# A change to a kernel

A Trainium2 kernel in raw Bass. Each change is traced through the code before it is run; then its result is given, and at the end why.

## The inputs

From the reference program:

~~~python
D_MODEL = 1024
BATCH = 1
SEQ = 512
DEPTH = 1
CTX_LEN = 256
GRID_W = 64
EPS = 1e-6
N_ATTN_HEADS = 8
ATTN_DH = 64
ATTN_DV = 2 * ATTN_DH
ATTN_QK_DIM = N_ATTN_HEADS * 2 * ATTN_DH
ATTN_V_DIM = N_ATTN_HEADS * ATTN_DV
ATTN_SCALE = ATTN_DH ** -0.5
ATTN_QBLOCK = 128
ROPE_THETA = 10000.0
ROPE_AXIS_DIM = ATTN_DH // 2
D_SSD = D_MODEL
SSD_HEADDIM = 64
SSD_HEADS = D_SSD // SSD_HEADDIM
SSD_GROUPS = 4
SSD_HPG = SSD_HEADS // SSD_GROUPS
SSD_STATE = 128
SSD_CONV_W = 3
SSD_CHUNK = 64
XBC_DIM = D_SSD + 2 * SSD_GROUPS * SSD_STATE
IN_SPLITS = (ATTN_QK_DIM, 2 * ATTN_QK_DIM, 2 * ATTN_QK_DIM + ATTN_V_DIM, 2 * ATTN_QK_DIM + ATTN_V_DIM + D_SSD, 2 * ATTN_QK_DIM + ATTN_V_DIM + D_SSD + XBC_DIM, 2 * ATTN_QK_DIM + ATTN_V_DIM + D_SSD + XBC_DIM + 2 * SSD_HEADS)
IN_COLS = IN_SPLITS[-1] + 2 * D_MODEL
N_EXPERTS = 64
EXPERT_FF = 256
SHARED_FF = 256
TOP_K = 8
N_EXPERT_GROUPS = 8
TOPK_GROUPS = 4
ROUTED_SCALE = 2.5
MOE_BLOCK = 128
DEPTH_2 = 2
N_MIXERS = 2
def setup_inputs(seed=0):
    out = dict(first_inputs(seed))
    for name, value in second_inputs(seed + 1).items():
        if name != "x":
            out[name + "_2"] = value
    return out
def setup_inputs(seed=0):
    import zlib
    import numpy as np
    out = dict(_drawn_inputs(seed))
    spreads = {}
    factors = {'lam_k2': 2.834,
     'd_skip': 2.707,
     'attn_norm_2': 2.748,
     'ffn_norm_2': 2.686,
     'a_q_norm_2': 8.0,
     'a_k_norm_2': 8.0,
     'b_gate_bias_f_2': 4.282,
     'b_gate_bias_b_2': 3.745,
     'b_out_norm_2': 6.084}
    for name, (base, spread) in spreads.items():
        noise = np.random.default_rng([zlib.crc32(name.encode()), seed]).standard_normal(out[name].shape)
        drawn = base * np.exp(spread * noise) if base else spread * noise
        out[name] = jnp.asarray(drawn.astype(out[name].dtype))
    for name, factor in factors.items():
        out[name] = (out[name] * factor).astype(out[name].dtype)
    return out
~~~

## The kernel

This version passes the check below. Parts that the changes do not touch are left out, as marked.

~~~python
from contextlib import ExitStack
import concourse.bass as bass
from concourse import mybir
from concourse.alu_op_type import AluOpType as ALU
ACT = mybir.ActivationFunctionType
AX = mybir.AxisListType
F32 = mybir.dt.float32
F32R = mybir.dt.float32r
BF16 = mybir.dt.bfloat16
I32 = mybir.dt.int32
U32 = mybir.dt.uint32
P = 128
D = 1024
KT = D // P
T = 512
TC = 256
TA = T + TC
TT = T // P
AT = TA // P
# ... lines 20 to 22 left out
E_N, E_F = 64, 256
# ... lines 24 to 29 left out
NSLOT = 3
ARENA = 43008
CHW = 2048
CH_ADA = 0
CH_QKV = CH_ADA + 2 * D // 256
CH_MOD = CH_QKV + 12
CH_XBC = CH_MOD + 4 * D // 256
# ... lines 37 to 39 left out
CH_SH = CH_OUT + 4
CH_DIL = CH_SH + 3
# ... lines 42 to 52 left out
VEC = {}
def _cols():
    at = 0
    for name, n in [("cc", 16), ("b_ada", 48), ("g_pre_mix", 8), ("g_post_mix", 8), ("g_pre_ffn", 8),
                    ("g_post_ffn", 8), ("g_subln", 1), ("conv_w", 48), ("conv_b", 16), ("d_skip", 8),
                    ("g_ssd", 8), ("attn_norm", 16), ("ffn_norm", 16), ("a_q_norm", 3), ("a_k_norm", 3),
                    ("b_out_norm", 8), ("lam", 256), ("dt_bias", 32), ("a_log", 32), ("router_bias", 64)]:
        VEC[name] = (at, n)
# ... lines 61 to 84 stand in the diff
    "lin_exp", "lin_gate", "lin_ln", "lin_raw", "lin_z", "lin_zt",
    "ff0_gated", "ff0_prod", "ff1_gated", "ff1_prod", "fn_sq", "fn_acc", "fn_hi", "fn_lo", "fn_ss", "fn_ln", "fn_rs",
# ... lines 87 to 93 left out
def two_blocks(nc, wstream, x_t, ctx_t, vecs, consts, rope_t, gmask_t, dmask_t, iota_t, w_dt, w_router,
               we_gu, we_down, w_z, w_gate_fb, h2, ys, x_saved, out_t, dbg, stop):
    ctx = ExitStack()
    with ctx:
        def sb(name, shape, dt=F32):
            return ctx.enter_context(nc.sbuf_tensor(name, shape, dt))
        made = {}
        def sem(name):
            if name in MOE_SEMS:
                name = BLOCK1_SEMS[6 + MOE_SEMS.index(name)]
            if name in BLOCK2_SEMS:
                name = BLOCK1_SEMS[BLOCK2_SEMS.index(name)]
            if name not in made:
                made[name] = ctx.enter_context(nc.semaphore(name))
            return made[name]
# ... lines 109 to 113 left out
        arena = sb("arena", [P, ARENA])
        arena_r = [nc.alloc_sbuf_tensor_at(f"arena_r{i}", [P, CHW], F32R, offset=arena_at + 4 * CHW * i)
                   for i in range(ARENA // CHW)]
        vec = sb("vec", [P, NVEC])
# ... lines 118 to 124 stand in the diff
        cs = sb("cs", [P, KT, 2])
        gain = sb("gain", [P, 40])
        small = sb("small", [P, 64])
        fold = sb("fold", [P, E_N])
        epst = sb("epst", [P, 1])
        ps = ctx.enter_context(nc.psum_tensor("ps", [P, 8, 512], F32))
        pf = ps[:, :, :].rearrange("p b n -> p (b n)")
        def bank(b, n=512, off=0):
            return pf[:, b * 512 + off:b * 512 + off + n]
        def view(at, *dims):
            n = 1
            for d in dims:
                n *= d
            ap = arena[:, at:at + n]
            if len(dims) == 2:
                return ap.rearrange("p (a b) -> p a b", b=dims[1])
            if len(dims) == 3:
                return ap.rearrange("p (a b c) -> p a b c", b=dims[1], c=dims[2])
            return ap
        def rounded(at, n):
            assert at % CHW + n <= CHW
            return arena_r[at // CHW][:, at % CHW:at % CHW + n]
        def rounded_rows(at, rows):
            return [rounded(at + T * i, T) for i in range(rows)]
        def split(ap, *dims):
            if len(dims) == 2:
                return ap.rearrange("p (a b) -> p a b", b=dims[1])
            return ap.rearrange("p (a b c) -> p a b c", b=dims[1], c=dims[2])
        def v(name, a=0, n=None):
            at, m = VEC[name]
            return vec[:, at + a:at + a + (m if n is None else n)]
        C = {name: cst[:, i, :] for i, name in enumerate(CONSTS)}
        XT = view(0, KT, T)
        HT = view(4096, KT, T)
        R = 8192
# ... lines 160 to 165 left out
        class Link:
            def __init__(self, eng, name):
                self.eng, self.sem, self.n = eng, sem(name), 0
            def __call__(self, ins):
                ins.then_inc(self.sem, 1)
                self.n += 1
                self.eng.wait_ge(self.sem, self.n)
# ... lines 173 to 176 left out
        def chunk_done(ins):
            ins.then_inc(sem("chunk_done"), 1)
        def load_exp_ln(act):
            act.preload_act_table_set("natural_log_exp_and_others")
# ... lines 181 to 190 left out
                act.wait_ge(sem("chunk_done"), c - 1)
# ... lines 192 to 198 left out
        def product(pe, out, c, at, rhs, start, stop, n=P):
# ... lines 200 to 203 left out
        def product3(pe, out, a, b, start, stop):
            pe.matmul(out, a[0], b[0], start=start, stop=False)
            pe.matmul(out, a[0], b[1], start=False, stop=False)
            return pe.matmul(out, a[1], b[0], start=False, stop=stop)
        def weight(c, at, n):
            return [whalf(c, part)[:, at:at + n] for part in range(2)]
        class Halved:
# ... lines 211 to 215 left out
            def high(self, act, i):
                act.activation(self.hi[i], self.src[i], ACT.Copy).then_inc(sem(self.name + "_hi"), 1)
            def low(self, dve, i):
                dve.wait_ge(sem(self.name + "_hi"), i + 1)
                dve.tensor_tensor(self.lo[i], self.src[i], self.hi[i].bitcast(F32),
                                  ALU.subtract).then_inc(sem(self.name + "_lo"), 1)
            def ready(self, pe, i):
                pe.wait_ge(sem(self.name + "_lo"), i + 1)
            def pair(self, i, tokens=slice(None)):
                return self.hi[i][:, tokens], self.lo[i][:, tokens]
            def tile(self, k, t):
# ... lines 227 to 237 stand in the diff
            act.wait_ge(sem("loaded"), 16 * NLOAD)
            act.activation(cs[:, :, :], split(v("cc"), KT, 2), ACT.Silu).then_inc(sem("ada_silu"), 1)
            act.wait_ge(sem("lam_dots"), 1)
            act.activation(small[:, 2:4], small[:, 0:2], ACT.Exp).then_inc(sem("lam_exp"), 1)
            act.wait_ge(sem("chunk_done"), CH_ADA + 8)
            act.activation(ADA_OUT, ADA_ROWS, ACT.Copy).then_inc(sem("ada_rows"), 1)
# ... lines 244 to 262 left out
            dve.tensor_tensor(fold[:, :], C["ident"][:, 0:E_N], C["ident"][:, E_N:P], ALU.add)
# ... lines 264 to 293 left out
        def norm(src, n, dst=None, scale=None, shift=None, residual=None, halves=None, phases4=False):
# ... lines 295 to 329 left out
                pe.matmul(ss, C["ones"], total, start=True, stop=True).then_inc(sem("norm_summed"), 1)
# ... lines 331 to 374 left out
        Q = view(R + 6144, H1, T)
        K = view(R + 10240, H1, TA)
        V = view(R + 16384, AT, D)
        W0 = R + 22528
# ... lines 379 to 393 stand in the diff
                halves_ready(pe, c)
                if ch >= 2:
                    pe.wait_ge(sem("qk_raw"), ch - 1)
                if ch < 8:
                    for j in range(2):
# ... lines 399 to 403 left out
                        if ch >= 4:
                            for k in range(KT):
                                QX.ready(pe, 8 + k)
                                mm = product3(pe, a[:, 1024 + j * 256:1280 + j * 256], weight(c, k * 256 + j * P, P),
                                              QX.pair(8 + k), k == 0, k == KT - 1)
                else:
                    for t in range(AT):
                        for k in range(KT):
# ... lines 412 to 419 stand in the diff
                QX.high(act, k)
            chunk_hi(act, CH_QKV + 1)
            for k in range(KT, 2 * KT):
                QX.high(act, k)
            for ch in range(12):
                a = acc(ch)
# ... lines 426 to 432 stand in the diff
                                       ACT.Copy)
                    act.activation(view(W0 + (ch % 2) * 1024, 1024), a[:, 0:1024], ACT.Copy).then_inc(sem("qk_raw"), 1)
                else:
                    act.activation(V[:, :, (ch - 8) * 256:(ch - 7) * 256], split(a, AT, 256),
                                   ACT.Copy).then_inc(sem("qk_raw"), 1)
                if ch + 2 < 12:
                    chunk_hi(act, CH_QKV + ch + 2)
        def qkv_gpsimd(pool):
            cos = rope[:, 0:1, :].to_broadcast([P, 2, T])
            chunk_lo(pool, CH_QKV)
            chunk_lo(pool, CH_QKV + 1)
            for ch in range(10):
                if ch < 8:
                    pool.wait_ge(sem("qk_raw"), ch + 1)
                    if ch >= 2:
                        pool.wait_ge(sem("qk_out"), ch - 1)
                    pool.tensor_tensor(view(W0 + 2048 + (ch % 2) * 1024, 2, 512), view(W0 + (ch % 2) * 1024, 2, 512),
                                       cos, ALU.mult).then_inc(sem("qk_cos"), 1)
                chunk_lo(pool, CH_QKV + ch + 2)
            pool.wait_ge(sem("chunk_done"), CH_QKV + 12)
            for k in range(KT):
# ... lines 454 to 464 stand in the diff
                dst = Q[:, 2 * ch:2 * ch + 2, :] if ch < 4 else K[:, 2 * (ch - 4):2 * (ch - 4) + 2, TC:TA]
                dve.tensor_tensor(dst, rot, view(W0 + 2048 + (ch % 2) * 1024, 2, 512),
                                  ALU.add).then_inc(sem("qk_out"), 1)
            dve.wait_ge(sem("chunk_done"), CH_QKV + 12)
# ... lines 469 to 516 left out
                pe.matmul(bank(7), C["ones"], view(SQ, 512), start=True, stop=True).then_inc(sem("da_ss"), 1)
# ... lines 518 to 530 left out
        def da_vector(dve):
            def row_max(n):
                s = SC[:, 16 * (n % 2):16 * (n % 2) + 16]
                for c in range(2):
                    dve.wait_ge(sem("da_scores"), 2 * n + c + 1)
                    dve.reduce_max(s[:, c:c + 1], pf[:, 1024 * c:1024 * c + TA], AX.X).then_inc(sem("da_max"), 1)
                    dve.wait_ge(sem("da_max"), 2 * n + c + 1)
                    dve.tensor_scalar(s[:, 2 + c:3 + c], s[:, c:c + 1], -0.125, None,
                                      ALU.mult).then_inc(sem("da_bias"), 1)
# ... lines 540 to 599 left out
        phases.append(dict(tensor=da_tensor, scalar=da_scalar, vector=da_vector))
        XBC = view(R + 6144, 16, TA)
# ... lines 602 to 607 stand in the diff
                a = acc(ch)
                halves_ready(pe, c)
                if ch >= 2:
                    pe.wait_ge(sem("xbc_taps"), ch - 1)
                for j in range(2):
                    for k in range(KT):
                        XX.ready(pe, k)
                        product3(pe, a[:, j * 512:j * 512 + 512], weight(c, k * 256 + j * P, P), XX.pair(k),
                                 k == 0, k == KT - 1)
                    for k in range(KT):
                        XX.ready(pe, 8 + k)
# ... lines 619 to 630 stand in the diff
        def xbc_scalar(act):
            def silu(ch):
# ... lines 633 to 635 left out
            chunk_hi(act, CH_XBC)
            for k in range(KT):
                XX.high(act, k)
# ... lines 639 to 644 stand in the diff
                    chunk_hi(act, CH_XBC + ch + 2)
                for j in range(2):
                    m = 2 * ch + j
                    for first, n, base in SEGS:
                        ins = act.activation(XBC[:, m, first:first + n], part(acc(ch), j, base, n, 0, n), ACT.Identity,
                                             scale=v("conv_w", 16 + m, 1), bias=v("conv_b", m, 1))
# ... lines 651 to 661 stand in the diff
                    for j in range(2):
                        m = 2 * ch + j
                        for first, n, base in SEGS:
                            o = XBC[:, m, first + 1 - lo:first + n - lo]
                            ins = dve.scalar_tensor_tensor(o, part(acc(ch), j, base, n, lo, n - 1 + lo),
                                                           v("conv_w", tap + m, 1), o, ALU.mult, ALU.add)
                    if lo == 0:
# ... lines 669 to 674 stand in the diff
        ACOL = view(S0 + 384, 2, AT, SSD_H)
        TOEND = view(S0 + 576, 2, AT, SSD_H)
        DECAY = view(S0 + 768, 2, AT, SSD_H)
        def flat(ap):
            return ap.rearrange("p a b c -> p (a b c)")
        def dt_vector(dve):
            link = Link(dve, "dt_link")
            tmp = view(S0 + 384, AT, 32)
            dve.wait_ge(sem("dt_raw"), 1)
            link(dve.tensor_tensor(tmp, split(bank(6, 192), AT, 32),
                                   v("dt_bias").unsqueeze(1).to_broadcast([P, AT, 32]), ALU.add))
            dve.scalar_tensor_tensor(view(S0 + 576, AT, 32), tmp, -1.0, tmp, ALU.mult, ALU.min).then_inc(sem("dt_abs"), 1)
            dve.wait_ge(sem("dt_ln"), 1)
            for d in range(2):
                ins = dve.scalar_tensor_tensor(DT[:, d], tmp[:, :, 16 * d:16 * d + 16], 0.0,
                                               view(S0 + 576, AT, 32)[:, :, 16 * d:16 * d + 16], ALU.max, ALU.add)
            link(ins)
            for d in range(2):
                ins = dve.scalar_tensor_tensor(
# ... lines 694 to 702 stand in the diff
            dve.wait_ge(sem("xbc_silu"), 4)
            for j in range(KT):
                dve.tensor_scalar(Y[:, j, :], XBC[:, j, TC:TA], v("d_skip", j, 1), None, ALU.mult)
        def dt_scalar(act):
            link = Link(act, "dt_act_link")
            load_exp_ln(act)
            link(act.activation(v("a_log"), v("a_log"), ACT.Exp))
# ... lines 710 to 715 stand in the diff
        def dt_tensor(pe):
            pe.wait_ge(sem("dta"), 1)
            pe.matmul(bank(6, 96), C["triu"], DTA[:, 0].rearrange("p a b -> p (a b)"), start=True, stop=True)
            pe.matmul(bank(6, 96, 96), C["tril"], DTA[:, 1].rearrange("p a b -> p (a b)"), start=True, stop=True)
            pe.matmul(bank(7, 192), C["ones"], flat(DTA), start=True, stop=True).then_inc(sem("dt_sums"), 1)
        def xbc_all_tensor(pe):
            xbc_tensor(pe)
# ... lines 723 to 732 stand in the diff
        phases.append(dict(gpsimd=xbc_gpsimd, tensor=xbc_all_tensor, scalar=xbc_all_scalar, vector=xbc_all_vector))
        STEPS = [(0, 0), (1, 1), (0, 1), (1, 0), (0, 2), (1, 5), (0, 3), (1, 4), (0, 4), (1, 3), (0, 5), (1, 2)]
# ... lines 735 to 767 left out
                    pe.wait_ge(sem("ssd_btok"), n)
# ... lines 769 to 773 left out
                mm.then_inc(sem("ssd_bturn"), 1)
# ... lines 775 to 784 left out
                pe.wait_ge(sem("ssd_btok"), n + 1)
# ... lines 786 to 834 left out
                act.wait_ge(sem("ssd_bturn"), n + 1)
                if n >= 1:
                    act.wait_ge(sem("ssd_statemm"), n)
                act.activation(BTOK, bank(2), ACT.Copy).then_inc(sem("ssd_btok"), 1)
# ... lines 839 to 929 left out
                act.wait_ge(sem("chunk_done"), CH_Z + g + 1)
# ... lines 931 to 948 left out
        def z_vector(dve):
            def out(g):
                dve.wait_ge(sem("z_rstd"), g + 1)
                for j in range(2):
                    y = Y[:, 2 * g + j, :]
                    ins = dve.scalar_tensor_tensor(y, y, v("g_ssd", 2 * g + j, 1), ZR[g % 2], ALU.mult, ALU.mult)
# ... lines 955 to 967 left out
        MT = view(R + 12288, 1024)
# ... lines 969 to 1004 left out
                act.wait_ge(sem("chunk_done"), c + 1)
# ... lines 1006 to 1018 left out
                act.wait_ge(sem("chunk_done"), CH_OUT + n + 1)
# ... lines 1020 to 1023 left out
        def merge_vector(dve):
            for k in range(KT):
                source_lo(dve, 2, k)
            for q in range(8):
# ... lines 1028 to 1031 left out
                dve.wait_ge(sem("chunk_done"), CH_MERGE + 2 * q + 2)
                dve.wait_ge(sem("merge_gate"), q + 1)
                dst = m if q % 2 == 0 else MT
# ... lines 1035 to 1129 left out
        def rt_tensor(pe):
            for k in range(KT):
                rows = slice(E_N * (k % 2), E_N * (k % 2) + E_N)
# ... lines 1133 to 1162 left out
            pe.matmul(bank(5, MAXBLK)[0:1], BECOL, C["ident"][:, 0:MAXBLK], start=True, stop=True).then_inc(sem("rt_turned"), 1)
# ... lines 1164 to 1180 left out
            act.wait_ge(sem("chunk_done"), CH_SH + 1)
            act.activation(SHID, split(acc(0)[:, 0:1024], 2, T), ACT.Silu).then_inc(sem("sh_silu"), 1)
        def rt_vector(dve):
# ... lines 1184 to 1227 left out
            link(dve.tensor_tensor_scan(INCL, C["ones"][:, 0:E_N], NB, 0.0, ALU.mult, ALU.add))
# ... lines 1229 to 1241 left out
            dst = DST8.rearrange("p a b -> p (a b)")
# ... lines 1243 to 1263 left out
            dve.wait_ge(sem("chunk_done"), CH_SH + 2)
# ... lines 1265 to 1371 left out
                pe.transpose(bank(6 + s, P), C["ident"], C["ident"]).then_inc(sem(f"moe_x_free{s}"), 1)
# ... lines 1373 to 1507 left out
            act.wait_ge(sem("chunk_done"), CH_SH + 3)
# ... lines 1509 to 1514 left out
        def dq(hq, g):
            return view(R + 4096 + 9216 * (hq % 2) + 3072 * g, 2, T)
        def dk(hq, g):
            return view(R + 5120 + 9216 * (hq % 2) + 3072 * g, 2, T)
        def dv(hq, g):
# ... lines 1520 to 1532 stand in the diff
        norm(XT, T, None, lambda k: v("attn_norm", k, 1), halves=DH, phases4=True)
# ... lines 1534 to 1536 left out
        NH, NU_Q = 18, 16
        def dil_half(h):
            return h // NH, h % NH // 6, h % 6 // 2, h % 2
        def dil_norm(h):
            hq, g, s, j = dil_half(h)
            return None if s == 2 else 12 * hq + 4 * g + 2 * s + j
# ... lines 1543 to 1545 left out
        LAST = 3 * NU_Q
        DU = 4 * NU_Q
        def dil_unit(u):
            return u // NU_Q, (u // 4) % 4, u % 4
        def score_bank(u):
# ... lines 1551 to 1556 stand in the diff
                c = CH_DIL + h // 2
                before = dil_norm(h - 1) if h else None
                def between(eighth):
                    if eighth == 1 and before is not None:
# ... lines 1561 to 1568 stand in the diff
                    pe.wait_ge(sem("dil_evac"), h - 1)
                out = bank(5 + h % 2)
# ... lines 1571 to 1585 left out
                if j == 0:
                    mm.then_inc(sem("dil_half"), 1)
                else:
                    chunk_done(mm)
# ... lines 1590 to 1600 stand in the diff
                if u % NU_Q == 0:
                    pe.wait_ge(sem("dil_out"), 12 * hq + 12)
# ... lines 1603 to 1615 stand in the diff
                if u >= 1:
                    pe.wait_ge(sem("dil_turned"), u)
                for t in range(AT):
                    mm = pe.transpose(bank(2, P, t * P), DPB[score_pair(u)][:, t * P:t * P + P], C["ident"])
                mm.then_inc(sem("dil_turn"), 1)
            def values(u):
                hq, hl, r = dil_unit(u)
                pe.wait_ge(sem("dil_turned"), u + 1)
                if u % 8 == 0 and u:
                    pe.wait_ge(sem("dil_o"), u // 8)
# ... lines 1626 to 1630 left out
                mm.then_inc(sem("dil_pv"), 1)
# ... lines 1632 to 1647 left out
        def dil_scalar(act):
            def evacuate(h):
                hq, g, s, j = dil_half(h)
                before, n = dil_norm(h - 1) if h else None, dil_norm(h)
# ... lines 1652 to 1654 left out
                    act.wait_ge(sem("dil_half"), h // 2 + 1)
                else:
                    act.wait_ge(sem("chunk_done"), CH_DIL + h // 2 + 1)
# ... lines 1658 to 1661 left out
                                   ACT.Copy).then_inc(sem("dil_evac"), 1)
                else:
                    if n >= 1:
                        act.wait_ge(sem("dil_qn"), n)
                        act.wait_ge(sem("dil_ss"), n)
                    act.activation(DRAW, bank(5 + h % 2), ACT.Copy)
                    act.activation(DSQ, bank(5 + h % 2), ACT.Square).then_inc(sem("dil_evac"), 1)
            def rstd(n):
                act.wait_ge(sem("dil_ss"), n + 1)
                if n >= 1:
                    act.wait_ge(sem("dil_qn"), n)
                act.activation(DRS, bank(7), ACT.Ln, scale=1.0 / 64, bias=epst[:, :]).then_inc(sem("dil_ln"), 1)
                act.wait_ge(sem("dil_ln"), n + 1)
                act.activation(DRS, DRS, ACT.Exp, scale=-0.5).then_inc(sem("dil_rstd"), 1)
            def turned(u):
                act.wait_ge(sem("dil_turn"), u + 1)
                if u >= 1:
                    act.wait_ge(sem("dil_pv"), u if u <= LAST else u - 1)
                act.activation(DPT[score_pair(u)].rearrange("p a b -> p (a b)"), bank(2, TA),
                               ACT.Copy).then_inc(sem("dil_turned"), 1)
            def exponent(u):
                s = SC[:, 4 * (u % 2):4 * (u % 2) + 4]
# ... lines 1684 to 1690 stand in the diff
            for h in range(NH):
                evacuate(h)
            for u in range(LAST):
# ... lines 1694 to 1706 left out
        def dil_gpsimd(pool):
# ... lines 1708 to 1712 left out
                    pool.wait_ge(sem("dil_qn"), n + 1)
                    if n >= 1:
                        pool.wait_ge(sem("dil_out"), n)
                    pool.tensor_tensor(DCO, DQN, rope[:, 0, :], ALU.mult).then_inc(sem("dil_cos"), 1)
                if h % 2 == 1 and h // 2 + 2 < 36:
                    chunk_lo(pool, CH_DIL + h // 2 + 2)
            pool.wait_ge(sem("chunk_done"), CH_DIL + 36)
            pool.dma_start(XT, x_saved).then_inc(sem("dil_loaded"), 16)
            chunk_lo(pool, CH_DILO)
            chunk_lo(pool, CH_DILO + 1)
            pool.wait_ge(sem("dil_loaded"), 80)
        def dil_vector(dve):
            def rotated(h):
                hq, g, s, j = dil_half(h)
# ... lines 1727 to 1747 stand in the diff
                dve.reciprocal(s[:, 3:4], s[:, 2:3]).then_inc(sem("dil_recip"), 1)
                dve.wait_ge(sem("dil_recip"), u + 1)
                dve.tensor_scalar(DPB[score_pair(u)], DPB[score_pair(u)], s[:, 3:4], None, ALU.mult).then_inc(sem("dil_prob"), 1)
            def output(q):
                dve.wait_ge(sem("dil_pv"), 8 * q + 8)
                dve.tensor_copy(OD[:, q, :].rearrange("p (u r) -> p r u", r=4),
                                split(bank(4), 4, P)).then_inc(sem("dil_o"), 1)
            for h in range(1, NH):
# ... lines 1756 to 1762 stand in the diff
                for h in dil_share(u):
# ... lines 1764 to 1773 stand in the diff
            output(DU // 8 - 1)
        phases.append(dict(tensor=dil_tensor, scalar=dil_scalar, vector=dil_vector, gpsimd=dil_gpsimd))
# ... lines 1776 to 1779 left out
        RCOL = small[:, 40:44]
        class Scaled:
# ... lines 1782 to 1807 left out
            def pair(self, pe, k):
                pe.wait_ge(sem("fn_lo"), 8 * self.m + k + 1)
            def sums(self, pe, at):
                pe.wait_ge(sem("fn_acc"), 7 * self.m + 7)
                pe.matmul(at, C["ones"], SQ_SUM, start=True, stop=True).then_inc(sem("fn_ss"), 1)
# ... lines 1813 to 1819 left out
        def project_out(name, base, at, hi_at):
            src = view(at, KT, T)
# ... lines 1822 to 1851 left out
                    dve.wait_ge(sem("chunk_done"), base + n + 1)
# ... lines 1853 to 1943 left out
                        dve.wait_ge(sem("chunk_done"), first + n + 1)
# ... lines 1945 to 1958 left out
                            dve.wait_ge(sem("chunk_done"), first + tiles + b // 16 + 1)
# ... lines 1960 to 1973 left out
        LQ = view(R, GH, T)
        LK = view(R + 2048, GH, T)
# ... lines 1976 to 2024 left out
        def lin_scalar(act):
# ... lines 2026 to 2032 left out
            for n in range(8):
                act.wait_ge(sem("chunk_done"), CH_GLA + n + 1)
# ... lines 2035 to 2044 left out
                if n >= 4:
                    for t in range(TT):
                        ins = act.activation(LV[:, t, (n - 4) * 256:(n - 3) * 256], acc2(n)[:, t * 256:t * 256 + 256], ACT.Copy,
                                             scale=RCOL[:, t:t + 1])
# ... lines 2049 to 2052 left out
        def lin_vector(dve):
            la = LA.rearrange("p a b c -> p (a b c)")
            def evacuate(n):
                dve.wait_ge(sem("chunk_done"), CH_GLA + n + 1)
                dst = (LQ, LK)[n // 2][:, 2 * (n % 2):2 * (n % 2) + 2, :]
# ... lines 2058 to 2062 left out
            for d in range(2):
                ins = dve.tensor_tensor(ZT[32 * d:32 * d + 16, :], pf[32 * d:32 * d + 16, 3072:3584], RS[32 * d:32 * d + 16, :],
# ... lines 2065 to 2126 left out
        def gla_tensor(pe):
            for h in range(GH):
# ... lines 2129 to 2149 left out
                for x, (d, i) in enumerate(KVS):
                    n = len(KVS) * h + x
                    c = ORDER[d][i]
                    rows = slice(64 * (c % 2), 64 * (c % 2) + 64)
# ... lines 2154 to 2170 left out
        def gla_vector(dve):
# ... lines 2172 to 2177 left out
            for h in range(GH):
                for d in range(2):
                    i = 2 * h + d
                    last = bank(d)[:, 63:T:64] if d == 0 else bank(d)[:, 0:T:64]
# ... lines 2182 to 2200 left out
                for odd in range(2):
                    rows = slice(64 * odd, 64 * odd + 64)
                    ins = dve.tensor_tensor(AMS[rows, :, 64 * odd:64 * odd + 64], AM[0][rows], AM[1][rows], ALU.add)
# ... lines 2204 to 2301 left out
                dve.wait_ge(sem("chunk_done"), CH_GLAR + g + 1)
# ... lines 2303 to 2354 left out
        def run(eng, name):
            for n, stage in enumerate(phases[:stop]):
# ... lines 2357 to 2359 left out
                if n == BLOCK1_STAGES - 1:
# ... lines 2361 to 2363 left out
                        eng.drain().then_inc(sem("semaphores_cleared"), 1)
                    eng.wait_ge(sem("semaphores_cleared"), 1)
        block = ctx.enter_context(nc.Block())
        @block.sync
        def _(sp):
            ada_sync(sp)
            for c in range(CH_END if stop is None else LIMIT):
                if c == CH_SH + 3:
                    moe_sync(sp)
                last = c - NSLOT
                if last in SPLIT and run_of(last) in LO_APART:
# ... lines 2375 to 2381 stand in the diff
                    sp.dma_start(out_t[:, k, :], XT[:, k, :]).then_inc(sem("out"), 16)
                sp.wait_ge(sem("out"), 16 * KT)
            else:
                sp.wait_ge(sem("stage_ended"), 4 * len(phases[:stop]))
                sp.dma_start(dbg, arena[:, :]).then_inc(sem("out"), 16)
                sp.dma_start(out_t, arena[:, 0:4096].rearrange("p (k t) -> p k t", t=T)).then_inc(sem("out"), 16)
                sp.wait_ge(sem("out"), 32)
# ... lines 2389 to 2400 left out
def program(nc, a, out_t, dbg=None, stop=None):
# ... lines 2402 to 2404 left out
    two_blocks(nc, a["wstream"], a["x_t"], a["ctx_t"], a["vecs"], a["consts"], a["rope_t"], a["gmask_t"],
               a["dmask_t"], a["iota_t"], a["w_dt"], a["w_router"], a["we_gu"], a["we_down"], a["w_z"],
               a["w_gate_fb"], h2, ys, x_saved, out_t, dbg, stop)
# ... lines 2408 to 2425 stand in the diff
    inv2 = np.float32(10000.0) ** (-np.arange(32, dtype=np.float32) / np.float32(32))
    phased = np.arange(T).reshape(P, 4).T.reshape(-1)
    ang2 = t[phased][:, None] * inv2[None, :]
    s, q = i[:, None] % 64, np.arange(64)[None, :]
    gmask = np.stack([s <= q, s > q], axis=1).astype(np.uint32)
    big = np.float32(-1e30)
# ... lines 2432 to 2438 stand in the diff
    import numpy as np
# ... lines 2440 to 2448 left out
    def ffn(gu, down):
        gu, out, t0 = chunks(gate_up(gu)), [], 0
        for n in FF_PARTS:
            b = down[t0 * P:(t0 + n) * P].reshape(n, P, 2, 4, P)
            first, last = b[:, :, 0].transpose(0, 2, 1, 3), b[:, :, 1].transpose(2, 0, 1, 3)
# ... lines 2454 to 2489 left out
    consts, rope1, rope2, gmask, dmask = _tables(np)
# ... lines 2491 to 2493 left out
    arrays = {
        "wstream": wstream, "x_t": feat(g["x"][0]), "ctx_t": feat(g["ctx"][0]), "vecs": vecs, "consts": consts,
        "rope_t": np.stack([rope1, rope2]), "gmask_t": gmask, "dmask_t": dmask.astype(ml_dtypes.bfloat16),
        "iota_t": np.concatenate([row(np.concatenate([np.tril(np.ones((8, 8)), -1).reshape(-1), np.arange(P),
                                                      P * np.arange(MAXBLK + 2)])),
                                  1 + np.arange(P)[:, None] + P * np.arange(TT).repeat(8) + T * np.tile(np.arange(8), TT),
# ... lines 2500 to 2517 left out
~~~

## The check

Each version is built for the chip and then run in the instruction-level simulator with its race detector on. The run must end, and the outputs must be finite and agree with the reference within bounds. A version can fail by a data race, a semaphore race, a deadlock, NaN or inf, wrong values, a read of memory that it has not written, or a refusal by the build. The simulator fills memory that was never written with NaN and refuses most reads of bytes that still belong to an earlier tile.

## Change 1, to the kernel above

~~~diff
--- before.py
+++ after.py
@@ -61,24 +61,24 @@
         at += n
     return at
 NVEC = _cols()
-CONSTS = ["ident", "ones", "rot", "pair", "triu", "tril", "triu_strict", "gtriu", "gtril"]
+CONSTS = ["ident", "ones", "pair", "triu", "tril", "triu_strict", "gtriu", "gtril"]
 BLOCK1_SEMS = (
     "qkv_hi", "qkv_lo", "xbc_hi", "xbc_lo", "source_hi", "source_lo",
     "mod", "mod_turned", "ada_rows", "ada_turned", "ada_silu", "lam_exp", "lam_dots", "da_bias", "da_diff", "da_exp", "da_head", "da_ln", "da_max", "da_norm", "da_recip", "da_rstd",
     "da_scores", "da_sq", "da_ss", "da_turn", "da_turned", "da_values", "dt_abs", "dt_diff", "dt_ln",
-    "dt_raw", "dt_sums", "dta", "qk_cos", "qk_out", "qk_raw", "qk_rot", "qk_sin", "ssd_btok", "ssd_bturn",
+    "dt_raw", "dt_sums", "dta", "qk_cos", "qk_out", "qk_raw", "qk_sin", "ssd_btok", "ssd_bturn",
     "ssd_cb", "ssd_cbmm", "ssd_ce", "ssd_decay", "ssd_decayed", "ssd_erow", "ssd_exp", "ssd_rows", "ssd_seg",
     "ssd_state", "ssd_statemm", "ssd_sub", "ssd_tridta", "ssd_xdt", "ssd_xturn", "ssd_xw", "ssd_y", "ssd_ymm",
     "xbc_mid", "xbc_silu", "xbc_taps", "z_gated", "z_ln",
     "z_out", "z_rstd", "z_silu", "z_sq", "z_sums", "merge_gate", "merge_prod", "merge_sum", "mix_out",
     "h2_turn", "h2_tok", "rt_halves", "rt_folded", "rt_logits", "rt_scores", "rt_mask", "rt_pos", "rt_blocks",
     "sh_silu", "rt_experts", "rt_turned", "rt_hot", "rt_listed", "rt_rows", "rt_link", "ada_link", "dt_link", "xbc_link",
-    "dt_act_link",
+    "dt_act_link", "wdt_hi", "wdt_lo", "dt_rows", "dt_rows_out", "dt_sum_link",
 )
 BLOCK2_SEMS = (
     "dil_proj", "dil_proj_hi", "dil_proj_lo", "gla_proj", "gla_proj_hi", "gla_proj_lo",
-    "dil_bias", "dil_cos", "dil_evac", "dil_exp", "dil_half", "dil_ln", "dil_max", "dil_o", "dil_out", "dil_prob",
-    "dil_pv", "dil_qn", "dil_recip", "dil_rot", "dil_rstd", "dil_scores", "dil_sin", "dil_ss", "dil_turn",
+    "dil_bias", "dil_cos", "dil_evac", "dil_exp", "dil_half", "dil_ln", "dil_o", "dil_out", "dil_prob",
+    "dil_pv", "dil_qn", "dil_recip", "dil_rstd", "dil_scores", "dil_sin", "dil_ss", "dil_turn",
     "dil_turned", "gla_attn", "gla_b", "gla_diff", "gla_eb", "gla_ekend", "gla_enb", "gla_k", "gla_kend",
     "gla_kturn", "gla_kturned", "gla_kv", "gla_last", "gla_masked", "gla_o", "gla_omm", "gla_q", "gla_state", "gla_summed",
     "gla_zeroed", "lg_ln", "lg_out", "lg_rstd", "lg_silu", "lg_sq", "lg_sums", "lin_abs", "lin_evac",
@@ -118,7 +118,6 @@
         cst = sb("cst", [P, len(CONSTS), P])
         rope = sb("rope", [P, 2, T])
         gmask = sb("gmask", [P, 2, 64], U32)
-        identb = sb("identb", [P, P], BF16)
         wdt = sb("wdt", [P, KT, 32])
         wrt = sb("wrt", [P, KT, E_N])
         mod = sb("mod", [P, 48, 2])
@@ -227,11 +226,11 @@
                 return self.pair(8 + k, slice(t * P, t * P + P)) if t < 2 else self.pair(k, slice((t - 2) * P, (t - 1) * P))
             def rebuild(self, eng, i):
                 return eng.tensor_tensor(self.src[i], self.hi[i].bitcast(F32), self.lo[i].bitcast(F32), ALU.add)
-        NLOAD = 9
+        NLOAD = 8
         def ada_sync(sp):
             for dst, src in ((vec[:, :], vecs), (cst[:, :, :], consts), (XT, x_t), (view(R, KT, TC), ctx_t),
                              (rope[:, :, :], rope_t[0]), (gmask[:, :, :], gmask_t),
-                             (identb[:, :], dmask_t[:, 2304:2432]), (wdt[:, :, :], w_dt),
+                             (wdt[:, :, :], w_dt),
                              (wrt[:, :, :], w_router)):
                 sp.dma_start(dst, src).then_inc(sem("loaded"), 16)
         def ada_scalar(act):
@@ -379,15 +378,16 @@
         def acc(n):
             return pf[:, (n % 2) * 1536:(n % 2) * 1536 + 1536]
         QX = Halved("qkv", R + 2048, R + 30720)
+        def swap_halves(sp, dst, src, done):
+            for to in range(0, P, 32):
+                at = to + 32 if to % 64 == 0 else to - 32
+                sp.dma_start(dst[to:to + 32, :], src[at:at + 32, :]).then_inc(sem(done), 16)
+        def qk_swap(sp, ch):
+            sp.wait_ge(sem("qk_raw"), ch + 1)
+            if ch >= 2:
+                sp.wait_ge(sem("qk_out"), ch - 1)
+            swap_halves(sp, view(R + 32768 + (ch % 2) * 1024, 1024), view(W0 + (ch % 2) * 1024, 1024), f"qk_swapped{ch % 2}")
         def qkv_tensor(pe):
-            def rotate(ch):
-                pe.wait_ge(sem("qk_raw"), ch + 1)
-                if ch >= 1:
-                    pe.wait_ge(sem("qk_out"), ch)
-                for j in range(2):
-                    mm = pe.matmul(bank(6 + j), C["rot"], view(W0 + (ch % 2) * 1024 + j * 512, 512),
-                                   start=True, stop=True)
-                mm.then_inc(sem("qk_rot"), 1)
             for ch in range(12):
                 c = CH_QKV + ch
                 a = acc(ch)
@@ -412,8 +412,6 @@
                             mm = product3(pe, a[:, t * 256:t * 256 + 256], QX.tile(k, t), weight(c, k * 256, 256),
                                           k == 0, k == KT - 1)
                 chunk_done(mm)
-                if 1 <= ch < 9:
-                    rotate(ch - 1)
         def qkv_scalar(act):
             chunk_hi(act, CH_QKV)
             for k in range(KT):
@@ -426,7 +424,7 @@
                 act.wait_ge(sem("chunk_done"), CH_QKV + ch + 1)
                 if ch < 8:
                     if ch >= 2:
-                        act.wait_ge(sem("qk_rot"), ch - 1)
+                        act.wait_ge(sem(f"qk_swapped{ch % 2}"), 64 * (ch // 2))
                         act.wait_ge(sem("qk_cos"), ch - 1)
                     if ch >= 4:
                         act.activation(K[:, 2 * (ch - 4):2 * (ch - 4) + 2, 0:TC], split(a[:, 1024:1536], 2, 256),
@@ -454,11 +452,11 @@
                 QX.rebuild(pool, 8 + k)
         def qkv_vector(dve):
             sin = rope[:, 1:2, :].to_broadcast([P, 2, T])
-            rot = split(pf[:, 3072:4096], 2, 512)
             for i in range(2 * KT):
                 QX.low(dve, i)
             for ch in range(8):
-                dve.wait_ge(sem("qk_rot"), ch + 1)
+                rot = view(R + 32768 + (ch % 2) * 1024, 2, 512)
+                dve.wait_ge(sem(f"qk_swapped{ch % 2}"), 64 * (ch // 2 + 1))
                 dve.tensor_tensor(rot, rot, sin, ALU.mult).then_inc(sem("qk_sin"), 1)
                 dve.wait_ge(sem("qk_cos"), ch + 1)
                 dve.wait_ge(sem("qk_sin"), ch + 1)
@@ -602,6 +600,21 @@
         Y = view(R + 18432, KT, T)
         SEGS = ((0, TC, 1024), (TC, T, 0))
         XX = Halved("xbc", R + 18432, R + 22528)
+        WDT = [rounded(R + 28672 + KT * 32 * part, KT * 32) for part in range(2)]
+        DT_ROWS = view(R + 30720, TA)[0:32, :]
+        def dt_products(pe):
+            pe.wait_ge(sem("wdt_lo"), 1)
+            for k in range(KT):
+                w = [half[:, 32 * k:32 * k + 32] for half in WDT]
+                product3(pe, bank(6)[0:32, :], w, XX.pair(k), k == 0, k == KT - 1)
+                mm = product3(pe, bank(7, TC)[0:32, :], w, XX.pair(8 + k), k == 0, k == KT - 1)
+            mm.then_inc(sem("dt_rows"), 1)
+        def dt_turn(pe):
+            pe.wait_ge(sem("dt_rows_out"), 1)
+            for t in range(AT):
+                mm = pe.matmul(bank(6, 32, t * 32), DT_ROWS[:, t * P:t * P + P], C["ident"][0:32, 0:32],
+                               start=True, stop=True)
+            mm.then_inc(sem("dt_raw"), 1)
         def xbc_tensor(pe):
             for ch in range(8):
                 c = CH_XBC + ch
@@ -619,12 +632,10 @@
                         mm = product3(pe, a[:, 1024 + j * 256:1280 + j * 256], weight(c, k * 256 + j * P, P),
                                       XX.pair(8 + k), k == 0, k == KT - 1)
                 chunk_done(mm)
-            for t in range(AT):
-                for k in range(KT):
-                    for i, half in enumerate(XX.tile(k, t)):
-                        mm = pe.matmul(bank(6, 32, t * 32), half.bitcast(F32), wdt[:, k, :],
-                                       start=(k == 0 and i == 0), stop=(k == KT - 1 and i == 1))
-            mm.then_inc(sem("dt_raw"), 1)
+                if ch == 5:
+                    dt_products(pe)
+                if ch == 6:
+                    dt_turn(pe)
         def part(a, j, base, n, lo, hi):
             at = base + j * n
             return a[:, at + lo:at + hi]
@@ -639,6 +650,7 @@
             chunk_hi(act, CH_XBC + 1)
             for k in range(KT, 2 * KT):
                 XX.high(act, k)
+            act.activation(WDT[0], wdt[:, :, :].rearrange("p a b -> p (a b)"), ACT.Copy).then_inc(sem("wdt_hi"), 1)
             for ch in range(8):
                 act.wait_ge(sem("chunk_done"), CH_XBC + ch + 1)
                 if ch + 2 < 8:
@@ -651,11 +663,20 @@
                 ins.then_inc(sem("xbc_mid"), 1)
                 if ch:
                     silu(ch - 1)
+                if ch == 5:
+                    act.wait_ge(sem("dt_rows"), 1)
+                    act.activation(DT_ROWS[:, TC:TA], bank(6)[0:32, :], ACT.Copy)
+                    act.activation(DT_ROWS[:, 0:TC], bank(7, TC)[0:32, :], ACT.Copy).then_inc(sem("dt_rows_out"), 1)
+                if ch == 6:
+                    dt_scalar(act)
             silu(7)
         def xbc_vector(dve):
             link = Link(dve, "xbc_link")
             for i in range(2 * KT):
                 XX.low(dve, i)
+            dve.wait_ge(sem("wdt_hi"), 1)
+            dve.tensor_tensor(WDT[1], wdt[:, :, :].rearrange("p a b -> p (a b)"), WDT[0].bitcast(F32),
+                              ALU.subtract).then_inc(sem("wdt_lo"), 1)
             for ch in range(8):
                 dve.wait_ge(sem("xbc_mid"), ch + 1)
                 for lo, tap in ((0, 0), (1, 32)):
@@ -669,6 +690,8 @@
                         link(ins)
                     else:
                         ins.then_inc(sem("xbc_taps"), 1)
+                if ch == 6:
+                    dt_vector(dve)
         S0 = R + 22528 + 7168
         DT = view(S0, 2, AT, SSD_H)
         DTA = view(S0 + 192, 2, AT, SSD_H)
@@ -694,9 +717,12 @@
                     DTA[:, d], DT[:, d], -1.0,
                     v("a_log", 16 * d, 16).unsqueeze(1).to_broadcast([P, AT, 16]), ALU.mult, ALU.mult)
             ins.then_inc(sem("dta"), 1)
+        def dt_sums_vector(dve):
+            link = Link(dve, "dt_sum_link")
             dve.wait_ge(sem("dt_sums"), 1)
             link(dve.tensor_copy(flat(ACOL), bank(6, 192)))
             dve.tensor_tensor(flat(TOEND), bank(7, 192), flat(ACOL), ALU.subtract).then_inc(sem("dt_diff"), 1)
+            dve.wait_ge(sem("chunk_done"), CH_XBC + 8)
             for k in range(KT):
                 ins = XX.rebuild(dve, k)
             link(ins)
@@ -710,6 +736,8 @@
             act.wait_ge(sem("dt_abs"), 1)
             link(act.activation(flat(TOEND), flat(TOEND), ACT.Exp))
             act.activation(flat(TOEND), flat(TOEND), ACT.Ln, bias=1.0).then_inc(sem("dt_ln"), 1)
+        def dt_sums_scalar(act):
+            load_exp_ln(act)
             act.wait_ge(sem("dt_diff"), 1)
             act.activation(flat(TOEND), flat(TOEND), ACT.Exp)
             act.activation(flat(DECAY), bank(7, 192), ACT.Exp)
@@ -723,10 +751,10 @@
             dt_tensor(pe)
         def xbc_all_scalar(act):
             xbc_scalar(act)
-            dt_scalar(act)
+            dt_sums_scalar(act)
         def xbc_all_vector(dve):
             xbc_vector(dve)
-            dt_vector(dve)
+            dt_sums_vector(dve)
         def xbc_gpsimd(pool):
             for c in range(CH_XBC, CH_XBC + 8):
                 chunk_lo(pool, c)
@@ -1520,13 +1548,14 @@
             return view(R + 6144 + 9216 * (hq % 2) + 3072 * g, TT, 256)
         DH = (rounded_rows(R + 22528, KT), rounded_rows(4096, KT))
         DRAW, DQN, DCO, DSQ, DRS = (view(R + 26624 + 512 * b, T) for b in range(5))
-        dmask = view(R + 29184, 1152).bitcast(BF16)
-        DPB = [view(R + 30336, TA), view(R + 4096, TA)]
-        DPT = [view(R + 31104, AT, P), view(R + 4096 + TA, AT, P)]
+        DSW = view(R + 32256, T)
+        dmask = split(view(R + 29184, 1536).bitcast(BF16), 4, TA)
+        DPB = [view(R + 30720, TA), view(R + 4096, TA)]
+        DPT = [view(R + 31488, AT, P), view(R + 4096 + TA, AT, P)]
         WZ = wrt[:, :, :].rearrange("p a b -> p (a b)")[:, 0:KT * 48]
         def dil_load_gpsimd(pool):
             pool.dma_start(rope[:, :, :], rope_t[1]).then_inc(sem("dil_loaded"), 16)
-            pool.dma_start(dmask, dmask_t[:, 0:2304]).then_inc(sem("dil_loaded"), 16)
+            pool.dma_start(dmask, dmask_t).then_inc(sem("dil_loaded"), 16)
             pool.dma_start(WZ, w_z).then_inc(sem("dil_loaded"), 16)
             pool.dma_start(x_saved, XT).then_inc(sem("dil_loaded"), 16)
             pool.wait_ge(sem("dil_loaded"), 64)
@@ -1551,6 +1580,11 @@
             return 5 * score_pair(u)
         def score_pair(u):
             return 1 if u >= LAST and u % 2 else 0
+        def dil_swap(sp, h):
+            n = dil_norm(h)
+            if n is not None:
+                sp.wait_ge(sem("dil_qn"), n + 1)
+                swap_halves(sp, DSW, DQN, "dil_swapped")
         def dil_tensor(pe):
             def project(h, aside=None):
                 hq, g, s, j = dil_half(h)
@@ -1561,8 +1595,6 @@
                         pair_sums(before, h - 1)
                     if eighth == 2 and aside is not None:
                         aside()
-                    if eighth == 6 and before is not None:
-                        rotate(before)
                 if j == 0:
                     halves_ready(pe, c)
                 if h >= 2:
@@ -1590,11 +1622,8 @@
             def pair_sums(n, h):
                 pe.wait_ge(sem("dil_evac"), h + 1)
                 if n >= 1:
-                    pe.wait_ge(sem("dil_out"), n)
+                    pe.wait_ge(sem("dil_ln"), n)
                 pe.matmul(bank(7), C["pair"], DSQ, start=True, stop=True).then_inc(sem("dil_ss"), 1)
-            def rotate(n):
-                pe.wait_ge(sem("dil_qn"), n + 1)
-                pe.matmul(bank(7), C["rot"], DQN, start=True, stop=True).then_inc(sem("dil_rot"), 1)
             def scores(u):
                 hq, hl, r = dil_unit(u)
                 rows, j, b = slice(64 * (hl % 2), 64 * (hl % 2) + 64), hl // 2, score_bank(u)
@@ -1603,13 +1632,10 @@
                     pe.wait_ge(sem("dil_evac"), NH * hq + NH)
                 if u >= 1:
                     pe.wait_ge(sem("dil_exp"), u if u <= LAST else u - 1)
-                pe.matmul(bank(b), identb[:, :], dmask[:, 512 * r:512 * r + 512], start=True, stop=False)
-                pe.matmul(bank(b), dq(hq, 0)[rows, j, r * P:r * P + P], dk(hq, 0)[rows, j, :], start=False, stop=True)
+                pe.matmul(bank(b), dq(hq, 0)[rows, j, r * P:r * P + P], dk(hq, 0)[rows, j, :], start=True, stop=True)
                 for g in (1, 2):
-                    o = bank(b + 1, P, P * (g - 1))
-                    pe.matmul(o, identb[:, :], dmask[:, 1920 + P * g:2048 + P * g], start=True, stop=False)
-                    mm = pe.matmul(o, dq(hq, g)[rows, j, r * P:r * P + P], dk(hq, g)[rows, j, r * P:r * P + P],
-                                   start=False, stop=True)
+                    mm = pe.matmul(bank(b + 1, P, P * (g - 1)), dq(hq, g)[rows, j, r * P:r * P + P],
+                                   dk(hq, g)[rows, j, r * P:r * P + P], start=True, stop=True)
                 mm.then_inc(sem("dil_scores"), 1)
             def turn(u):
                 pe.wait_ge(sem("dil_prob"), u + 1)
@@ -1684,7 +1710,7 @@
                 act.wait_ge(sem("dil_bias"), u + 1)
                 if u >= 1:
                     act.wait_ge(sem("dil_turn"), u if u <= LAST else u - 1)
-                act.activation(DPB[score_pair(u)], bank(score_bank(u), TA), ACT.Exp, scale=0.125,
+                act.activation(DPB[score_pair(u)], bank(score_bank(u), TA), ACT.Exp, scale=-1.0,
                                bias=s[:, 1:2], accum_out=s[:, 2:3]).then_inc(sem("dil_exp"), 1)
             chunk_hi(act, CH_DIL)
             chunk_hi(act, CH_DIL + 1)
@@ -1727,21 +1753,20 @@
                 n = dil_norm(h)
                 dve.wait_ge(sem("dil_rstd"), n + 1)
                 if n >= 1:
-                    dve.wait_ge(sem("dil_rot"), n)
                     dve.wait_ge(sem("dil_cos"), n)
                 dve.scalar_tensor_tensor(DQN, DRAW, v(("a_q_norm", "a_k_norm")[s], g, 1), DRS,
                                          ALU.mult, ALU.mult).then_inc(sem("dil_qn"), 1)
-                dve.wait_ge(sem("dil_rot"), n + 1)
-                dve.tensor_tensor(bank(7), bank(7), rope[:, 1, :], ALU.mult).then_inc(sem("dil_sin"), 1)
+                dve.wait_ge(sem("dil_swapped"), 64 * (n + 1))
+                dve.tensor_tensor(DSW, DSW, rope[:, 1, :], ALU.mult).then_inc(sem("dil_sin"), 1)
                 dve.wait_ge(sem("dil_sin"), n + 1)
                 dve.wait_ge(sem("dil_cos"), n + 1)
-                dve.tensor_tensor((dq, dk)[s](hq, g)[:, j, :], bank(7), DCO, ALU.add).then_inc(sem("dil_out"), 1)
-            def row_max(u):
+                dve.tensor_tensor((dq, dk)[s](hq, g)[:, j, :], DSW, DCO, ALU.add).then_inc(sem("dil_out"), 1)
+            def masked_max(u):
                 s = SC[:, 4 * (u % 2):4 * (u % 2) + 4]
+                a = bank(score_bank(u), TA)
                 dve.wait_ge(sem("dil_scores"), u + 1)
-                dve.reduce_max(s[:, 0:1], bank(score_bank(u), TA), AX.X).then_inc(sem("dil_max"), 1)
-                dve.wait_ge(sem("dil_max"), u + 1)
-                dve.tensor_scalar(s[:, 1:2], s[:, 0:1], -0.125, None, ALU.mult).then_inc(sem("dil_bias"), 1)
+                dve.tensor_tensor_reduce(a, a, dmask[:, u % 4, :], -0.125, 3e38, ALU.add, ALU.min,
+                                         s[:, 1:2]).then_inc(sem("dil_bias"), 1)
             def probs(u):
                 s = SC[:, 4 * (u % 2):4 * (u % 2) + 4]
                 dve.wait_ge(sem("dil_exp"), u + 1)
@@ -1756,7 +1781,7 @@
                 if dil_norm(h - 1) is not None:
                     rotated(h - 1)
             for u in range(LAST):
-                row_max(u)
+                masked_max(u)
                 probs(u)
                 if u % 8 == 0 and u:
                     output(u // 8 - 1)
@@ -1764,10 +1789,10 @@
                     if dil_norm(h - 1) is not None:
                         rotated(h - 1)
             output(LAST // 8 - 1)
-            row_max(LAST)
+            masked_max(LAST)
             for u in range(LAST, DU):
                 if u + 1 < DU:
-                    row_max(u + 1)
+                    masked_max(u + 1)
                 probs(u)
                 if u % 8 == 0 and u > LAST:
                     output(u // 8 - 1)
@@ -2375,7 +2400,16 @@
                     sp.wait_ge(sem("chunk_lo"), SPLIT.index(last) + 1)
                 elif last >= 0:
                     sp.wait_ge(sem("chunk_done"), last + 1)
+                if last == CH_DIL - 1:
+                    sp.wait_ge(sem("semaphores_cleared"), 1)
+                if last == CH_DIL:
+                    dil_swap(sp, 0)
                 sp.dma_start(ring[:, c % NSLOT, :], wstream[c]).then_inc(sem(f"slot{c % NSLOT}_full"), 16)
+                if CH_QKV <= last < CH_QKV + 8:
+                    qk_swap(sp, last - CH_QKV)
+                if CH_DIL <= last < CH_DIL + 35:
+                    dil_swap(sp, 2 * (last - CH_DIL) + 1)
+                    dil_swap(sp, 2 * (last - CH_DIL) + 2)
             if stop is None:
                 for k in range(KT):
                     ff1_ready(sp, k)
@@ -2408,18 +2442,14 @@
 def _tables(np):
     i = np.arange(P)
     eye = np.eye(P)
-    rot = np.zeros((P, P))
-    for h in range(2):
-        for j in range(32):
-            rot[64 * h + 32 + j, 64 * h + j] = -1.0
-            rot[64 * h + j, 64 * h + 32 + j] = 1.0
     pair = (i[:, None] // 64 == i[None, :] // 64) * 1.0
     triu = (i[:, None] <= i[None, :]) * 1.0
-    mats = [eye, np.ones((P, P)), rot, pair, triu, triu.T, triu - eye, triu * pair / 16.0, triu.T * pair / 16.0]
+    mats = [eye, np.ones((P, P)), pair, triu, triu.T, triu - eye, triu * pair / 16.0, triu.T * pair / 16.0]
     consts = np.stack(mats, axis=1).astype(np.float32)
     def cs(ang):
         ang = np.concatenate([ang, ang, ang, ang], axis=-1)
-        return np.stack([np.cos(ang).T, np.sin(ang).T], axis=1).astype(np.float32)
+        sign = np.where(np.arange(P) % 64 < 32, -1.0, 1.0)[:, None]
+        return np.stack([np.cos(ang).T, sign * np.sin(ang).T], axis=1).astype(np.float32)
     t = np.arange(T, dtype=np.float32)
     inv1 = np.float32(10000.0) ** (-np.arange(0, 32, 2, dtype=np.float32) / np.float32(32))
     ang1 = np.concatenate([np.floor(t / 64)[:, None] * inv1, (t % 64)[:, None] * inv1], axis=-1)
@@ -2432,7 +2462,7 @@
     m0 = [np.where(np.abs(phased[None, :] - (4 * i + r)[:, None]) <= 64, 0, big) for r in range(4)]
     m1 = np.where(np.abs(i[None, :] - i[:, None]) <= 64, 0, big)
     m2 = np.where((i[None, :] - i[:, None]) % 4 == 0, 0, big)
-    dmask = np.concatenate(m0 + [m1, m2, eye], axis=1)
+    dmask = np.concatenate([m for r in range(4) for m in (m0[r], m1, m2)], axis=1)
     return consts, cs(ang1), cs(ang2), gmask, dmask
 def kernel(**inputs):
     import ml_dtypes
~~~

### Trace

1. Inventory of the diff, in order.
   - `CONSTS` loses `rot`. `BLOCK1_SEMS` loses `qk_rot` and gains `wdt_hi`, `wdt_lo`, `dt_rows`, `dt_rows_out`, `dt_sum_link`. `BLOCK2_SEMS` loses `dil_max` and `dil_rot`.
   - `identb` and its load go; `NLOAD` is 8.
   - QKV: rotation by matmul into banks 6-7 becomes four DMAs into `R + 32768`, on `qk_swapped0/1`.
   - XBC: dt is computed as rows in banks 6 and 7 after ch 5, turned after ch 6, with `dt_scalar` and `dt_vector` moved inside the loops.
   - Dilated attention: `DSW` at `R + 32256`, a wider `dmask`, moved `DPB` and `DPT`, `dil_swap`, and `tensor_tensor_reduce` for mask and maximum.
   - The sync loop gains swaps and a wait on `semaphores_cleared`; `_tables` gets signed sines and a 3072-column mask.

2. Loads. The remaining destinations are vec, cst, XT, ctx, rope, gmask, wdt, wrt: eight, so `16 * NLOAD` = 128 is reached. `mats` has eight entries and so has `CONSTS`, in the same order.

3. Rotation values. The old `rot` gave out[j] = -q[32+j] and out[32+j] = q[j]. `swap_halves` reads 32 for to=0, 0 for to=32, 96 for 64, 64 for 96. The sign is -1 where `p % 64 < 32`. The products match.

4. QKV space and order. R = 8192, so `R + 32768` = 40960, and two buffers of 1024 end at 43008 = `ARENA`, in bounds. The `Halved` body is left out, so the exact end of the half at `R + 30720` is unseen; a ctx half of 8*256 = 2048 would end at 32768.
   - ch 0 and 1: the swap waits `qk_raw` 1 and 2. ch 2 also waits `qk_out` 1, so buffer 0 has been read.
   - ACT overwrites W0 buffer 0 at ch 2 after `qk_swapped0` >= 64 and `qk_cos` 1. At ch 7 it needs `qk_swapped1` >= 192, the swaps of 1, 3 and 5.
   - DVE at ch 7 waits 64*4 = 256 on semaphore 1: swaps 1, 3, 5, 7.
   - Could increments of two swaps mix on one semaphore? Swap ch+2 waits `qk_out` of ch, which follows DVE's wait for the full count of swap ch. They cannot.

5. Can the sync queue block QKV? The swap of ch follows the issue of chunk ch+3. `qk_raw` ch+1 needs chunk ch and swap ch-2, both already issued. `qk_out` needs `qk_cos`, from the Pool loop, which needs chunks no later than ch+1. Progress holds through ch 7.

6. dt rows. `WDT` at 36864 is a multiple of 2048, so two parts of 256 pass the assert in `rounded`. ACT writes the high part and DVE the low after `wdt_hi`; PE waits `wdt_lo`. `product3` gives [32, 512] in bank 6 and [32, 256] in bank 7, while `acc` uses banks 0-5. ACT waits `dt_rows`, raised by the last matmul; PE matmuls complete in program order, as the Trainium skill's TensorE page says, so bank 6 is complete too.
   - `dt_turn` overwrites bank 6 only after `dt_rows_out`. Its six matmuls take K = 32 and write 32 disjoint columns each. Columns 0:256 of `DT_ROWS` are ctx, as in the old `tile` order.
   - `DT_ROWS` starts at R+30720. `DECAY` ends at R+29696+960 = R+30656. They are disjoint. Where the chunk halves lie is left out.

7. Deadlock around ch 6? ACT sits in `dt_scalar` waiting `dt_abs`. DVE has received `xbc_mid` 7, finishes the taps and waits `dt_raw`. PE completes chunk 6 and waits `dt_rows_out`, which ACT issued at ch 5. DVE then waits `dt_ln`, from ACT. The ring of waits opens, and `xbc_mid` 8 follows.

8. Split of `dt_vector`. A second `Link` on `dt_link` would start at n = 0 against a nonzero count; `dt_sum_link` is a new name, so its first wait is sound. The removed protection of `rebuild`, which came with `dt_raw` being last, is replaced by `chunk_done` CH_XBC+8. PE's dt products precede that point. `dt_sums_scalar` reloads the exp/ln set after the last Silu. The Silu calls after the earlier preload need their own set; the ScalarE page says the back end places a load before each activation needing one.

9. Bank 7 in the dilated phase. `pair_sums(n)` now waits `dil_ln` n instead of `dil_out` n. Its remaining reader is the Ln of n-1, which raises `dil_ln` n. DVE no longer touches bank 7, so this closes.

10. `DSW` and `DQN`. The swap waits only `dil_qn` n+1, without `dil_out` n. Is the old `DSW` still being read? The `dil_out` instruction of n-1 stands ahead of the `dil_qn` instruction of n on DVE, whose queue is strict FIFO. The printed code rests elsewhere on a last DVE instruction's increment covering earlier ones (`xbc_taps`). `DQN` is rewritten only after DVE has passed `dil_swapped` 64*n and `dil_cos` n, closing the DMA's and Pool's reads.

11. Sync order in block 2. `dil_qn` is an aliased semaphore, so a stale count could release a swap early. The wait on `semaphores_cleared` at `last == CH_DIL - 1` precedes the first swap. Swap 0 needs project(1), in chunk CH_DIL. Swap 2 needs the pair sum in project(3), chunk CH_DIL+1, loaded. For last = CH_DIL+k, swap 2k+2 needs chunk k+1, also loaded. The final k = 34 reaches h = 70; h = 71 has s = 2 and no norm. Norms run 0..47 in h order, so the 64*(n+1) counts fit.

12. Mask and maximum. With product form (a + mask) * -0.125 reduced by min from 3e38, `s[:,1:2]` = -0.125*max. Exp with scale -1.0 gives exp(0.125x - 0.125max). Masked entries give -1.25e29, exp 0. The Trainium skill does not state this instruction's argument order. One input is PSUM, the other SBUF, and the output is fp32, all permitted. ACT reads after `dil_bias`; PE rewrites after `dil_exp`. Row r holds 512+128+128 = 768 columns, and `u % 4` is r.

13. Space. `dmask` covers R+29184..30720, `DPB` to 31488, `DPT` to 32256, `DSW` to 32768. They do not overlap. The DMA of `dmask` has a [P, 4, 768] destination and a [P, 3072] source, with equal elements. Whether the builder accepts unlike ranks is not settled by the printed lines.

14. Weighing. No printed line shows a certain fault. The riskiest new access is the DMA write to `DSW`, closed by `sp.wait_ge(sem("dil_qn"), n + 1)` behind DVE's in-order stream. The remaining doubt lies in the mask DMA's shapes and in unseen arena neighbours. A pass is forecast.

Verdict before the run: it passes the check (chance of passing: 75 in 100).

### Result

The version passed the check.

## Why change 1 passed

A near version failed with a semaphore race:

~~~text
SemaphoreRace: SP (I-113) increments semaphore 106:qk_swapped from 64 to 80 and is not ordered after DVE (I-18516)'s wait for it >= 64, which can be met by SP (I-106) (incremented it to 16), SP (I-107) (incremented it to 32), SP (I-108) (incremented it to 48), SP (I-109) (incremented it to 64) and also by SP (I-107) (incremented it to 32), SP (I-108) (incremented it to 48), SP (I-109) (incremented it to 64) and this update: on hardware the wait may pass after either.
~~~

From that version to this one:

~~~diff
--- before.py
+++ after.py
@@ -387,5 +387,5 @@
             if ch >= 2:
                 sp.wait_ge(sem("qk_out"), ch - 1)
-            swap_halves(sp, view(R + 32768 + (ch % 2) * 1024, 1024), view(W0 + (ch % 2) * 1024, 1024), "qk_swapped")
+            swap_halves(sp, view(R + 32768 + (ch % 2) * 1024, 1024), view(W0 + (ch % 2) * 1024, 1024), f"qk_swapped{ch % 2}")
         def qkv_tensor(pe):
             for ch in range(12):
@@ -425,5 +425,5 @@
                 if ch < 8:
                     if ch >= 2:
-                        act.wait_ge(sem("qk_swapped"), 64 * (ch - 1))
+                        act.wait_ge(sem(f"qk_swapped{ch % 2}"), 64 * (ch // 2))
                         act.wait_ge(sem("qk_cos"), ch - 1)
                     if ch >= 4:
@@ -457,5 +457,5 @@
             for ch in range(8):
                 rot = view(R + 32768 + (ch % 2) * 1024, 2, 512)
-                dve.wait_ge(sem("qk_swapped"), 64 * (ch + 1))
+                dve.wait_ge(sem(f"qk_swapped{ch % 2}"), 64 * (ch // 2 + 1))
                 dve.tensor_tensor(rot, rot, sin, ALU.mult).then_inc(sem("qk_sin"), 1)
                 dve.wait_ge(sem("qk_cos"), ch + 1)
@@ -2401,6 +2401,7 @@
                 elif last >= 0:
                     sp.wait_ge(sem("chunk_done"), last + 1)
+                if last == CH_DIL - 1:
+                    sp.wait_ge(sem("semaphores_cleared"), 1)
                 if last == CH_DIL:
-                    sp.wait_ge(sem("semaphores_cleared"), 1)
                     dil_swap(sp, 0)
                 sp.dma_start(ring[:, c % NSLOT, :], wstream[c]).then_inc(sem(f"slot{c % NSLOT}_full"), 16)
~~~

The easiest place to break is the DMA count behind the QKV half swap. Each `swap_halves` issues four DMAs of 16, and the swap of ch 1 needs only `qk_raw` 2, so it can be in flight with the swap of ch 0. In the near version both counted on `qk_swapped`. The message shows DVE's wait for 64 met either by I-106 to I-109, or by three of those plus I-113, likely the first DMA of the next swap. 64 then does not prove that swap 0 has landed.

Here `f"qk_swapped{ch % 2}"` separates neighbouring swaps. Swaps on one semaphore are two chunks apart, and the later is held by `sp.wait_ge(sem("qk_out"), ch - 1)`. That count comes after DVE's wait for swap ch-2. ACT's wait is closed too: at ch it waits for `64 * (ch // 2)` before raising the `qk_raw` that swap ch needs. DVE's last wait on semaphore 1 is 256, for swaps 1, 3, 5 and 7.

The deciding rule, no increment of a later update may meet a wait meant for an earlier one, comes from the message. The DMA page agrees: with two DMAs in flight on one semaphore, the later one's increments can meet the earlier one's wait, so each in-flight slot needs its own semaphore.

On a chip. No chip run of this version is shown, and a pass in the simulator leaves that open.

The trace in hindsight. The forecast was right. Step 4 decided it: it asked whether increments of two swaps could mix and closed this with `qk_out`. That closes DVE's wait, and ACT's wait on the same semaphores too, since the increments it counts are made by then; `qk_raw` also orders the next swap after ACT's wait, which step 4 did not say. Step 14 ranked `DSW` as the riskiest access, but the near version broke at `qk_swapped`. The pass settles for the build and simulator the doubts on the `dmask` DMA shapes, on the argument order of `tensor_tensor_reduce`, and on the unseen arena neighbours of steps 4 and 6. Those rested in part on left-out lines.

To carry over. When a matmul is replaced by several DMAs into a double buffer, check for every waiter that the next DMA group on the same semaphore cannot be issued before that wait has passed or before all the increments it counts have been made; if neither order holds, add a wait that gives one of them, or use a semaphore per buffer.
